# A change to a kernel

A Trainium2 kernel in raw Bass. Each change is traced through the code before it is run; then its result is given, and at the end why.

## The inputs

From the reference program:

~~~python
D_MODEL = 1024
BATCH = 1
SEQ = 256
DEPTH = 1
DEC_BATCH = 8
DEC_SEQ = 4
PAST_LEN = 2048
PAGE_SIZE = 128
RW_HEADS = 8
RW_HEAD_DIM = 64
RW_WIDTH = RW_HEADS * RW_HEAD_DIM
DECAY_LORA = 64
ICLR_LORA = 64
GATE_LORA = 128
RW_PROJ = 3 * RW_WIDTH + DECAY_LORA + ICLR_LORA + GATE_LORA
GN_EPS = 64e-5
CONV_WIDTH = D_MODEL - RW_WIDTH
CONV_GROUPS = 8
CONV_K = 31
LN_EPS = 1e-5
MIX_WIDTH = RW_WIDTH + CONV_WIDTH
IN_PROJ = RW_PROJ + 2 * CONV_WIDTH
N_MEM = 256
X_HEADS = 4
X_HEAD_DIM = D_MODEL // X_HEADS
ATTN_SCALE = X_HEAD_DIM ** -0.5
N_EXPERTS = 32
TOP_K = 4
D_EXPERT = D_MODEL
SWIGLU_LIMIT = 7.0
SWIGLU_ALPHA = 1.702
NORM_EPS = 1e-5
kernel_name = "hybrid_rwkv7_conformer_memxattn_moe_step"
~~~

The reference program's inputs, by name, type and shape:

~~~text
x_prompt: float32 [1, 256, 1024]
x_sample: float32 [8, 4, 1024]
mem_prompt: float32 [1, 256, 1024]
state_shift: float32 [1, 8, 1792]
state_wkv: float32 [1, 8, 8, 64, 64]
state_conv: float32 [1, 8, 30, 512]
cache_mem_k: float32 [1, 8, 256, 4, 256]
cache_mem_v: float32 [1, 8, 256, 4, 256]
g_mix: float32 [1, 1024]
w_in: float32 [1, 1024, 2816]
mu_shift: float32 [1, 1792]
w0: float32 [1, 512]
w_decay_up: float32 [1, 64, 512]
a0: float32 [1, 512]
w_iclr_up: float32 [1, 64, 512]
w_glora_up: float32 [1, 128, 512]
k_k: float32 [1, 512]
k_a: float32 [1, 512]
r_k: float32 [1, 8, 64]
gn_g: float32 [1, 512]
gn_b: float32 [1, 512]
dw_w: float32 [1, 31, 512]
dw_b: float32 [1, 512]
cln_g: float32 [1, 512]
cln_b: float32 [1, 512]
w_out: float32 [1, 1024, 1024]
g_xattn: float32 [1, 1024]
g_mem: float32 [1, 1024]
w_q: float32 [1, 1024, 1024]
w_mk: float32 [1, 1024, 1024]
w_mv: float32 [1, 1024, 1024]
w_o: float32 [1, 1024, 1024]
g_moe: float32 [1, 1024]
w_router: float32 [1, 1024, 32]
b_router: float32 [1, 32]
w_moe_gate: float32 [1, 32, 1024, 1024]
b_moe_gate: float32 [1, 32, 1024]
w_moe_up: float32 [1, 32, 1024, 1024]
b_moe_up: float32 [1, 32, 1024]
w_moe_down: float32 [1, 32, 1024, 1024]
b_moe_down: float32 [1, 32, 1024]
g_final: float32 [1024]
~~~

## The kernel

This version passes the check below. Parts that the changes do not touch are left out, as marked.

~~~python
from contextlib import ExitStack
import concourse.bass as bass
from concourse import mybir
F32 = mybir.dt.float32
I32 = mybir.dt.int32
ALU = mybir.AluOpType
ACT = mybir.ActivationFunctionType
AX = mybir.AxisListType
P = 128
D = 1024
KT = D // P
SEQ = 256
NB, NT = 8, 4
TOK = SEQ + NB * NT
TT = 3
NE, TOPK = 32, 4
CAP = 64
ROUNDS = -(-TOK // CAP)
PAIRS = NE // 2
SLOTS = 6
RW = 14
CT = 4
# ... lines 23 to 27 left out
TW = NC * CH
MEM = 256
# ... lines 30 to 32 left out
W_IN_ORDER = (12, 13, 4, 5, 6, 7, 0, 1, 2, 3, 8, 9, 10, 11, 14, 18, 15, 19, 16, 20, 17, 21)
VEC = dict(g_mix=0, g_mem=8, g_x=16, g_moe=24, mu=32, w0=46, a0=50, k_k=54, k_a=58, r_k=62, gn_g=66, gn_b=70,
           dw_b=74, cln_g=78, cln_b=82, dw_w=86)
VECW = 86 + CT * TAPS
# ... lines 37 to 44 left out
FIRST_SLOT = 2
FRONT_FILLS = [sum(f[2] == i for f in FRONT) for i in range(SLOTS)]
def front_fill(name, part):
    at = [f[:2] for f in FRONT].index((name, part))
    slot = FRONT[at][2]
    return slot, sum(f[2] == slot for f in FRONT[:at])
def build(nc, A, O):
    with ExitStack() as ctx:
# ... lines 53 to 56 left out
        def part(base, at, *dims):
            n = 1
            for d in dims:
                n *= d
            a = base[:, at:at + n]
            names = "abcd"[:len(dims)]
            if len(dims) == 1:
                return a
            return a.rearrange(f"p ({' '.join(names)}) -> p {' '.join(names)}", **dict(zip(names, dims)))
        SLOT = 4 * D
        ring = sb("ring", [P, SLOTS * SLOT])
        scratch = ring[:, 2 * SLOT:]
        arena = sb("arena", [P, 23224])
        xT = sb("xT", [P, KT, TT * P])
        const = sb("const", [P, CONSTW])
        vec = sb("vec", [P, VECW])
# ... lines 73 to 76 left out
        def V(name, c=0):
            return vec[:, VEC[name] + c:VEC[name] + c + 1]
        ident, ones, mean64, istack = C("ident"), C("ones"), C("mean64"), C("istack")
# ... lines 80 to 86 left out
        hT = part(arena, 0, KT, TOK)
# ... lines 88 to 91 left out
        mix = part(arena, 8448, KT, TOK)
# ... lines 93 to 99 left out
        gate = part(arena, 18104, CT, TW)
        QR = part(arena, 19384, CT, NC, 3 * CH)
        lora_wa = part(arena, 19384, 512)
        lora_g = part(arena, 19384 + 512, 512)
        shift_in = part(arena, 19384 + 1024, RW, NB)
        tlora = part(arena, 19384 + 1152, 2, TW)
        q = part(arena, 19384, KT, TOK)
        probs = part(arena, 12984, 8, MEM)
        probsT = part(arena, 15032, 2, 8, P)
        osam = part(arena, 17080, MEM)
        ssam = part(arena, 10752, NB, MEM)
        ssamT = part(arena, 2304, 2 * NB, P)
        rs_mem = tmp2[:, 0, 0:MEM]
        x_tok = part(arena, 0, TT, D)
        h_tok = part(arena, 3072, TT, D)
        g_row = arena[:, 6144:7168]
        gf_row = arena[:, 7168:8192]
# ... lines 117 to 119 left out
        b_gate = arena[0:NE, 10752:11776]
        b_up = arena[0:NE, 11776:12800]
        b_down = arena[0:NE, 12800:13824]
# ... lines 123 to 129 left out
        combT = arena[0:NE, 18304:18688]
        one_e = part(arena, 18688, 2, CAP)[0:NE]
        w_r = part(arena, 18816, KT, NE)
        b_r = arena[:, 19072:19104]
# ... lines 134 to 136 left out
        tie = part(arena, 19320, TT, NE)
        tiecum = part(arena, 19416, TT, NE)
        mask = part(arena, 19512, TT, NE)
        comb = part(arena, 19608, TT, NE + 2)
        pos = part(arena, 19710, TT, NE + 2)
        zero = arena[:, 19812:19844]
        need = arena[:, 19844:19847]
# ... lines 144 to 149 stand in the diff
        y = x_tok
        before, iota, valid = C("before"), C("iota"), C("valid")
        pext = part(scratch, 0, RW, PEXT)
        z = part(scratch, 4160, RW, TW)
# ... lines 154 to 178 left out
        t1 = part(scratch, 10240, CT, TW)
# ... lines 180 to 182 left out
            return QBp[:, n, :, :] if n < NC - 1 else bt[:, :, 0:P]
        ps = ctx.enter_context(nc.psum_tensor("ps", [P, 8, 512], F32))
        psX = ps[:, 0:2, :].rearrange("p b f -> p (b f)")
        psY = ps[:, 2:4, :].rearrange("p b f -> p (b f)")
# ... lines 187 to 201 stand in the diff
        slot_in = [sem(f"slot_in{i}") for i in range(SLOTS)]
        slot_free = [sem(f"slot_free{i}") for i in range(SLOTS)]
        block = ctx.enter_context(nc.Block())
        def counted(eng):
            n = {}
            def tell(name, ins, wait=True):
                ins.then_inc(S[name], 1)
                n[name] = n.get(name, 0) + 1
                if wait:
                    eng.wait_ge(S[name], n[name])
# ... lines 212 to 220 left out
        def _(sp):
            sp.dma_start(xT[:, :, :], A["xT"]).then_inc(S["x_in"], 16)
            sp.dma_start(const[:, :], A["const"]).then_inc(S["const_in"], 16)
            sp.dma_start(vec[:, :], A["vec"]).then_inc(S["const_in"], 16)
            sp.dma_start(memT, A["memT"]).then_inc(S["mem_in"], 16)
            sp.dma_start(shift_in, A["shift"]).then_inc(S["shift_ld"], 16)
            def fill(name, n, *waits):
                i, _ = front_fill(name, n)
                for s, v in waits:
                    sp.wait_ge(S[s], v)
                src = A[name][n]
                dst = part(ring, i * SLOT, src.shape[1])
                sp.dma_start(dst, src).then_inc(slot_in[i], 16)
            fill("w_in", 0)
            fill("w_in", 1)
            sp.dma_start(lora_wa, A["lora_wa"]).then_inc(S["lora_in"], 16)
            sp.dma_start(lora_g, A["lora_g"]).then_inc(S["lora_in"], 16)
            for c in range(CT):
                sp.dma_start(ext[:, c, TAPS - 1 + SEQ:].rearrange("p (b t) -> p b t", b=NB)[:, :, 0:TAPS - 1],
                             A["conv"][:, c, :, :]).then_inc(S["ext_ld"], 16)
            for n in range(2, 6):
                fill("w_in", n, ("p_ps", 4 * (n - 1)))
            fill("w_mk", 0, ("p_ps", 20))
            fill("w_mk", 1, ("p_ps", 22))
            fill("w_mv", 0, ("mk_ps", 4))
            sp.wait_ge(S["z_ps"], INV)
            sp.dma_start(S0s, A["states"]).then_inc(S["state_ld"], 16)
# ... lines 248 to 254 stand in the diff
            fill("cache_k", 1)
            fill("cache_k", 2, ("wout_ps", 4))
            fill("cache_k", 3, ("wout_ps", 8))
            fill("cache_v", 0, ("q_ps", 4))
            fill("cache_v", 1, ("q_ps", 8))
            fill("cache_v", 2, ("sk_ps", 1))
            fill("cache_v", 3, ("sk_ps", 2))
            fill("w_o", 0, ("sk_ps", 3))
# ... lines 263 to 271 stand in the diff
            def experts(q, s, first):
                for n, (w, p) in enumerate(MATRICES):
                    for c in range(2):
                        i = (FIRST_SLOT + 2 * n + c) % SLOTS
                        if first and n < 3:
                            sem_, val = last_front[i]
                            sp.wait_ge(S[sem_], val)
                        else:
                            sp.wait_ge(slot_free[i], 2 * s + n // 3)
                        src = w[bass.ds(2 * q + p, 1), c * 512:(c + 1) * 512, :]
                        sp.dma_start(part(ring, i * SLOT, 4, D), src.rearrange("a (k p) f -> p (a k) f", p=P)).then_inc(slot_in[i], 16)
# ... lines 283 to 285 left out
            sp.wait_ge(S["route_ready"], 1)
# ... lines 287 to 291 left out
            for j in range(TT):
                sp.wait_ge(S["out_ready"], j + 1)
                sp.dma_start(O["y"][:, j, :], h_tok[:, j, :]).then_inc(S["out_sent"], 16)
            sp.wait_ge(S["out_sent"], 16 * TT)
            sp.wait_ge(S["osent"], 16 * 3)
            sp.wait_ge(S["conv_sent"], 16 * 9)
            sp.wait_ge(S["state_sent"], 16)
# ... lines 299 to 306 left out
        def _(pool):
# ... lines 308 to 317 left out
            pool.wait_ge(S["shift_ld"], 16)
# ... lines 319 to 331 left out
            for c in range(CT):
                pool.dma_start(O["conv"][:, c, 0, :], ext[:, c, SEQ:SEQ + TAPS - 1]).then_inc(S["conv_sent"], 16)
                pool.dma_start(O["conv"][:, c, 1:, :],
                               ext[:, c, TAPS - 1 + SEQ:].rearrange("p (b t) -> p b t", b=NB)[:, :, NT:]).then_inc(S["conv_sent"], 16)
# ... lines 336 to 345 left out
            pool.wait_ge(S["s0_out"], NC - 1)
            pool.dma_start(O["state_p"], S0T).then_inc(S["state_sent"], 16)
            pool.wait_ge(S["mv_out"], 4)
# ... lines 349 to 355 stand in the diff
        @block.tensor
        def _(pe):
            readers = {}
            def take(*banks):
                for b in banks:
                    for s, v in readers.pop(b, []):
# ... lines 362 to 368 stand in the diff
                    b = banks[(first + m) % len(banks)]
# ... lines 370 to 378 stand in the diff
                take(bank)
                for k in range(KT):
                    last = mm(ps[:, bank, 0:w], ones, src[:, k, :], k == 0, k == KT - 1)
                last.then_inc(S["sum_ps"], 1)
# ... lines 383 to 396 stand in the diff
                take(c)
                mm(ps[:, c, 0:TW], lora_wa[0:64, c * P:(c + 1) * P], tlora[0:64, 0, :]).then_inc(S["lora_ps"], 1)
            for c in range(CT):
                take(4 + c)
                mm(ps[:, 4 + c, 0:TW], lora_wa[64:P, c * P:(c + 1) * P], z[64:P, 12, :]).then_inc(S["lora_ps"], 1)
            for c in range(CT):
                pe.wait_ge(S["sw_done"], c + 1)
                mm(ps[:, c, 0:TW], lora_g[:, c * P:(c + 1) * P], tlora[:, 1, :]).then_inc(S["lora_ps"], 1)
                readers[c] = [("g_done", c + 1)]
                readers[4 + c] = [("a_done", c + 1)]
            pe.wait_ge(S["sq_done"], 3)
# ... lines 408 to 411 left out
            last.then_inc(S["sum_ps"], 1)
            def mem_piece(i):
                if i < 16:
                    m, first, steps = i // 2, 4 * (i % 2), 4
# ... lines 416 to 418 left out
                    out, done, reader = ps[:, b, 0:MEM], "mk_ps", ("mk_out", m + 1)
                else:
                    m, first, steps = (i - 16) // 4, 2 * (i % 4), 2
                    b = 4 + (m + 2) % 4
                    slot_i, f = front_fill("w_mv", m // 2)
                    out, done, reader = ps[:, b, :], "mv_ps", ("mv_out", m + 1)
                if first == 0:
                    pe.wait_ge(slot_in[slot_i], 16 * (f + 1))
# ... lines 427 to 432 left out
                if first + steps == KT:
                    last.then_inc(S[done], 1)
                    readers[b] = [reader]
            pe.wait_ge(S["mem_h"], KT)
# ... lines 437 to 443 left out
            last.then_inc(S["sum_ps"], 1)
# ... lines 445 to 529 left out
            for n in range(NC - 1):
                pe.wait_ge(S["s0_out"], n) if n else pe.wait_ge(S["lt_copied"], 3)
                W, Y = (lambda o, c: ps[o, 0, c * CH:(c + 1) * CH]), (lambda o, c: ps[o, 2, c * P:(c + 1) * P])
                heads(lambda c, h, o, *at: mm(W(o, c), QK[o, n, c, 0:CH], Vtok[o, n, c, :], *at),
                      lambda c, h, o, *at: mm(W(o, c), QR[o, c, n, 0:CH], S0T[o, c, :], *at)).then_inc(S["ws_ps"], 1)
                mem_piece(12 + 5 * n)
                pe.wait_ge(S["ws_out"], n + 1)
                heads(lambda c, h, o, *at: mm(ps[o, 1, c * CH:(c + 1) * CH], XT[o, n, c, o], Wsb[o, c, :])).then_inc(S["u_ps"], 1)
# ... lines 538 to 541 left out
                heads(lambda c, h, o, *at: mm(Y(o, c), S0T[o, c, :], QR[o, c, n, CH:3 * CH], *at),
                      lambda c, h, o, *at: mm(Y(o, c), Vtok[o, n, c, :], QK[o, n, c, CH:3 * CH], *at),
                      lambda c, h, o, *at: mm(Y(o, c), Usb[o, c, :], QB(n)[o, c, :], *at)).then_inc(S["ys_ps"], 1)
                mem_piece(14 + 5 * n)
                pe.wait_ge(S["s_out"], n + 1)
                heads(lambda c, h, o, *at: mm(ps[o, 3, c * CH:(c + 1) * CH], Ssb[o, c, :], ident[o, o])).then_inc(S["st_ps"], 1)
                mem_piece(15 + 5 * n)
                mem_piece(16 + 5 * n)
            pe.wait_ge(S["state_ld"], 16)
# ... lines 551 to 560 left out
            heads(lambda c, h, o, *at: mm(ps[o, 0, c * CH:(c + 1) * CH], QK[o, n, c, 0:CH], Vtok[o, n, c, :])).then_inc(S["ws_ps"], 1)
            pe.wait_ge(S["ws_out"], NC)
            heads(lambda c, h, o, *at: mm(ps[o, 1, c * CH:(c + 1) * CH], XT[o, n, c, o], Wsb[o, c, :])).then_inc(S["u_ps"], 1)
# ... lines 564 to 575 left out
            last.then_inc(S["sum_ps"], 1)
# ... lines 577 to 585 left out
            last.then_inc(S["sum_ps"], 1)
            pe.wait_ge(S["yc"], 1)
            pe.wait_ge(S["sq_done"], 4)
            for c in range(CT):
                last = mm(ps[:, 0, 0:TOK], ones, t1[:, c, 0:TOK], c == 0, c == CT - 1)
            last.then_inc(S["sum_ps"], 1)
            pe.wait_ge(S["snew"], 1)
            pe.wait_ge(S["sq_done"], 5)
# ... lines 594 to 606 stand in the diff
                h, t = u // 2, u % 2
                for k in range(2):
                    last = mm(ps[:, h, t * MEM:(t + 1) * MEM], q[:, 2 * h + k, t * P:(t + 1) * P], memK[:, 2 * h + k, :], k == 0, k == 1)
            last.then_inc(S["s_ps"], 1)
            for n in range(4):
                i, f = front_fill("cache_k", n)
                keys = part(ring, i * SLOT, 2, KT, MEM)
                pe.wait_ge(slot_in[i], 16 * (f + 1))
                for b in range(2):
                    for k in range(2):
                        for h in range(XH):
                            last = mm(ps[32 * h:32 * h + 32, 4 + n, b * MEM:(b + 1) * MEM], q[:, 2 * h + k, SEQ:TOK],
                                      keys[:, b, 2 * h + k, :], k == 0, k == 1)
                last.then_inc(S["sk_ps"], 1)
            pe.wait_ge(S["s_norm"], 1)
            for t in range(2):
                for m in range(2):
# ... lines 624 to 634 stand in the diff
                    for m in range(2):
# ... lines 636 to 641 stand in the diff
                vals = part(ring, i * SLOT, 2, 2, D)
                pe.wait_ge(slot_in[i], 16 * (f + 1))
                for j in range(4):
                    for h in range(XH):
                        last = mm(ps[32 * h:32 * h + 32, 4, 0:MEM], ssamT[:, 4 * n + j, 32 * h:32 * h + 32],
                                  vals[:, j // 2, j % 2, h * MEM:(h + 1) * MEM], n == 0 and j == 0, n == 3 and j == 3)
                last.then_inc(S["sv_ps"], 1)
            pe.wait_ge(S["so_out"], 1)
            for d in range(2):
                last = nc.tensor.transpose(ps[:, 5, d * P:(d + 1) * P], osam[:, d * P:(d + 1) * P], ident)
# ... lines 652 to 673 stand in the diff
                    nc.tensor.matmul(psG[:, j * NE:(j + 1) * NE], ones if i < j else before, mask[:, i, :],
                                     start=(i == 0), stop=(i == j))
            for i in range(TT):
# ... lines 677 to 697 stand in the diff
                    i = (FIRST_SLOT + slots + k // 4) % SLOTS
                    if k % 4 == 0:
                        pe.wait_ge(slot_in[i], 16 * (fill + 1 + FRONT_FILLS[i]))
                    for h in range(2):
                        last = nc.tensor.matmul(ps[CAP * h:CAP * h + CAP, :], lhs(k), part(ring, i * SLOT, 4, D)[:, k % 4, h * 512:(h + 1) * 512],
                                                start=(k == 0), stop=(k == KT - 1 and bias is None), skip_group_check=True)
                    if k % 4 == 3:
                        last.then_inc(slot_free[i], 1)
                if bias is not None:
                    for h in range(2):
                        last = nc.tensor.matmul(ps[CAP * h:CAP * h + CAP, :], bias[0], bias[1][:, h * 512:(h + 1) * 512],
                                                start=False, stop=True, skip_group_check=True)
                    last.then_inc(S[done], 1)
            def step(r, q, s):
                def in_xe(p):
                    return lambda k: xe[:, k, p, :]
                def in_hT(k):
                    return hexT[:, k % 4, k // 4, :]
                def turn_hid(st):
                    pe.wait_ge(S["hid_ready"], st + 1)
# ... lines 718 to 720 left out
                    pe.wait_ge(S["hT_ready"], st + 1)
                def scatter(p):
                    pe.wait_ge(S["ye_ready"], 2 * s + p + 1)
                    for j in range(TT):
                        t = 3 * p + j
                        if t >= 2:
                            pe.wait_ge(S["y_added"], 6 * s + 3 + t - 1)
# ... lines 728 to 733 left out
                pe.wait_ge(S["y_added"], 6 * s + 2)
# ... lines 735 to 739 left out
                pe.wait_ge(S["y_added"], 6 * s + 3)
                for p in range(2):
                    for j in range(TT):
                        last = nc.tensor.transpose(psY[:, p * 512 + j * P:p * 512 + (j + 1) * P],
                                                   wpick[:, j, p, :, :].rearrange("t a c -> t (a c)"), ident)
                last.then_inc(S["wpickT_done"], 1)
                pe.wait_ge(S["one_ready"], s + 1)
                pe.wait_ge(S["xe_ready"], s + 1)
                product(psG, in_xe(0), 0, 2 * s, (one_e[:, 0, :], b_gate), "gate_done")
                product(psU, in_xe(0), 2, 2 * s, (one_e[:, 0, :], b_up), "up_done")
# ... lines 750 to 761 stand in the diff
        def _(act):
            a = nc.scalar
            tell = counted(act)
            def copy(out, in_, scale=1.0):
                return a.activation(out, in_, ACT.Copy, scale=scale)
            act.wait_ge(S["x_in"], 16)
            tell("sq_done", a.activation(mix, xT[:, :, 0:TOK], ACT.Square), False)
            act.wait_ge(S["mem_in"], 16)
            tell("sq_done", a.activation(part(arena, 4352, KT, MEM), memT, ACT.Square), False)
            def inv_root(need, out, in_, scale, eps_at=None):
                act.wait_ge(*need)
                bias = 0.0 if eps_at is None else eps[:, eps_at:eps_at + 1]
                tell("log", a.activation(out, in_, ACT.Ln, scale=scale, bias=bias))
                tell("root", a.activation(out, out, ACT.Exp, scale=-0.5), False)
# ... lines 776 to 778 left out
            for i, c in enumerate(W_IN_ORDER[:RW]):
                act.wait_ge(S["p_ps"], i + 1)
# ... lines 781 to 787 left out
            for j in range(CT):
                act.wait_ge(S["p_ps"], RW + 2 * j + 2)
                if j >= 2:
                    act.wait_ge(S["u_done"], 2 * (j - 1))
                else:
                    act.wait_ge(S["mem_h"], KT)
                tell("convgate", a.activation(tmp2[:, j % 2, 0:TOK], ps[:, (RW + 2 * j + 1) % 8, 0:TOK], ACT.Sigmoid), False)
            for c in range(CT):
                act.wait_ge(S["lora_ps"], c + 1)
                if c == 0:
                    act.wait_ge(S["const_in"], 32)
# ... lines 799 to 824 left out
            for n in range(NC):
                act.wait_ge(S["tok_ps"], n + 1)
                src = ps[:, 4 + n % 2, :].rearrange("p (w c j) -> p w c j", w=2, c=CT)
# ... lines 828 to 859 left out
            tell("sq_done", a.activation(t1[:, :, 0:TOK], mix[:, CT:, :], ACT.Square), False)
            act.wait_ge(S["yc"], 1)
            tell("sq_done", a.activation(tsq[:, :, 0:TOK], yT[:, :, 0:TOK], ACT.Square), False)
            inv_root((S["sum_ps"], 7), rs[:, :], ps[:, 0, 0:TOK], 1.0 / (CT * P), 0)
# ... lines 864 to 871 stand in the diff
                tell("q_out", copy(q[:, m, :], ps[:, m, 0:TOK]), False)
            act.wait_ge(S["s_max"], 1)
# ... lines 874 to 887 stand in the diff
            for d in range(2):
# ... lines 889 to 907 stand in the diff
                act.wait_ge(S["disp_done"], s + 1)
                nc.scalar.activation(xe[:, :, :, :].rearrange("p k a c -> p (k a c)"), psX, ACT.Copy).then_inc(S["xe_ready"], 1)
                act.wait_ge(S["wpickT_done"], s + 1)
                nc.scalar.activation(gT[:, :, :], psY.rearrange("p (a t) -> p a t", a=2)[:, :, 0:TT * P], ACT.Copy).then_inc(S["gT_ready"], 1)
                for p in range(2):
                    st = 2 * s + p
                    act.wait_ge(S["g_ready"], st + 1)
# ... lines 915 to 928 stand in the diff
            tell = counted(dve)
            def tt(out, x, y, op):
                return v.tensor_tensor(out, x, y, op)
            def stt(out, x, s, y, o0, o1):
                return v.scalar_tensor_tensor(out, x, s, y, o0, o1)
            def link(ins):
                tell("dve_c", ins)
            MUL, ADD, SUB = ALU.mult, ALU.add, ALU.subtract
            dve.wait_ge(S["const_in"], 32)
            dve.wait_ge(S["x_in"], 16)
            def norm(n, src, out, rs, w, g, done):
                dve.wait_ge(S["root"], n)
# ... lines 941 to 943 left out
            dve.wait_ge(S["h_done"], KT)
# ... lines 945 to 965 left out
            dve.wait_ge(S["ext_ld"], 64)
# ... lines 967 to 977 left out
            dve.wait_ge(S["sum_ps"], 3)
            tell("kk_max", v.tensor_scalar(tmp, ps[:, 4:8, 0:TW], 64.0, 1e-24, MUL, ALU.max), False)
# ... lines 980 to 984 left out
            dve.wait_ge(S["root"], 3)
# ... lines 986 to 1016 left out
            dve.wait_ge(S["sum_ps"], 4)
            tell("mix_b", stt(mix[:, 0:CT, :], ps[:, 4:8, 0:TOK], 64.0, z[:, 8:12, 0:TOK], MUL, MUL))
            conv(1, 2)
            for n in range(NC):
                keep = C("causal" if n < NC - 1 else "causal_s").unsqueeze(1).broadcast_to([P, CT, P])
                dve.wait_ge(S["cm_ps"], 2 * n + 1)
                src = ps[:, 2 * (n % 2), :].rearrange("p (c t) -> p c t", c=CT)
# ... lines 1024 to 1075 left out
            tt(Wsb.rearrange("p c i -> p (c i)"), ps[:, 0, 0:256], WY.rearrange("p c i -> p (c i)"), ADD).then_inc(S["ws_out"], 1)
# ... lines 1077 to 1089 left out
            cv = mix[:, CT:, :]
            dve.wait_ge(S["sum_ps"], 5)
            link(v.tensor_scalar(rs[:, :], ps[:, 1, 0:TOK], 1.0 / (CT * P), None, MUL))
            tell("cc", tt(cv, cv, rsb, SUB))
            y0 = yT[:, :, 0:TOK]
            dve.wait_ge(S["sum_ps"], 6)
# ... lines 1096 to 1098 left out
            tell("snew", tt(S0f, S0f, ps[:, 4:8, :], ADD))
            S0c = S0s.rearrange("p c b i -> p (c b) i")
            tell("snew", tt(S0c, S0c, PCs[:, :, :].rearrange("p c b -> p (c b)").unsqueeze(2).broadcast_to([P, CT * NB, CH]), MUL), False)
            dve.wait_ge(S["root"], 4)
            link(tt(cv, cv, rsb, MUL))
            for c in range(CT):
# ... lines 1105 to 1121 stand in the diff
            dve.wait_ge(S["s_exp"], 8)
            link(v.reciprocal(asum[:, 0:8], asum[:, 0:8]))
            tell("s_norm", tt(probs, probs, asum[:, 0:8].unsqueeze(2).broadcast_to([P, 8, MEM]), MUL))
            dve.wait_ge(S["sk_ps"], 4)
            dve.wait_ge(S["conv_sent"], 16 * 9)
            link(tt(ssam, ps[:, 4:8, :].rearrange("p n (b m) -> p (n b) m", b=2),
                              C("not_sample").unsqueeze(2).broadcast_to([P, NB, MEM]), ADD))
            flat_s = ssam.rearrange("p b m -> p (b m)")
            link(v.tensor_reduce(amax[:, 8:9], flat_s, AX.X, ALU.max))
            tell("ss_max", v.tensor_scalar(amax[:, 8:9], amax[:, 8:9], -1.0 / 16, None, MUL))
            dve.wait_ge(S["ss_exp"], 1)
            link(v.reciprocal(asum[:, 8:9], asum[:, 8:9]))
            tell("ss_norm", v.tensor_scalar(flat_s, flat_s, asum[:, 8:9], None, MUL))
            for m in range(KT):
# ... lines 1136 to 1146 stand in the diff
                nc.vector.scalar_tensor_tensor(logit[:, j, :], psT[:, j * NE:(j + 1) * NE], rstd[:, j:j + 1], b_r,
                                               ALU.mult, ALU.add).then_inc(S["dve_m"], 1)
            link.n += 3
            dve.wait_ge(S["dve_m"], link.n)
# ... lines 1151 to 1154 left out
            nc.vector.tensor_scalar(ntop, top8[:, :, 0], -1.0, None, ALU.mult).then_inc(S["max_done"], 1)
# ... lines 1156 to 1160 left out
            nc.vector.tensor_reduce(need, over[:, :, :], AX.X, ALU.add).then_inc(S["dve_m"], 1)
            dve.wait_ge(S["pool_c"], 1)
            for j in range(TT):
                nc.vector.tensor_tensor_scan(tiecum[:, j, :], zero, tie[:, j, :], 0.0, ALU.mult, ALU.add).then_inc(S["dve_m"], 1)
            link.n += 4
            dve.wait_ge(S["dve_m"], link.n)
            link(nc.vector.tensor_scalar(need, need, -1.0, 4.0, ALU.mult, ALU.add))
            for j in range(TT):
                link(nc.vector.scalar_tensor_tensor(tie[:, j, :], tiecum[:, j, :], need[:, j:j + 1], tie[:, j, :], ALU.is_le, ALU.mult))
# ... lines 1170 to 1182 stand in the diff
            nc.vector.tensor_scalar(pos[:, :, 0:NE], pos[:, :, 0:NE], CAP - 1.0, None, ALU.add).then_inc(S["dve_m"], 1)
            nc.vector.tensor_reduce(load, psG[:, TT * NE:(TT + 1) * NE], AX.X, ALU.max).then_inc(S["dve_m"], 1)
# ... lines 1185 to 1197 stand in the diff
            PICKS, LINKS = 2, 4
            per_round = (PAIRS + 1) * PICKS + PAIRS * LINKS
            def make_pick(q, link):
                for p in range(2):
                    nc.vector.tensor_tensor(pick[:, :, p, :], iota[:, 0:CAP].unsqueeze(1).broadcast_to([P, TT, CAP]),
                                            pos[:, :, bass.ds(2 * q + p, 1)].broadcast_to([P, TT, CAP]), ALU.is_equal).then_inc(S["dve_m"], 1)
# ... lines 1204 to 1210 left out
            def next_round(r):
                nc.vector.tensor_scalar(pos[:, :, 0:NE], pos[:, :, 0:NE], -float(CAP), None, ALU.add).then_inc(S["round_pos"], 1)
                dve.wait_ge(S["round_pos"], r + 1)
                make_pick(0, Chain(dve, S["dve_m"], base + r * per_round))
            def step(r, q, s):
# ... lines 1216 to 1219 left out
                def gate(p):
                    dve.wait_ge(S["gate_done"], 2 * s + p + 1)
                    nc.vector.tensor_scalar(gmin, psG, 7.0, None, ALU.min).then_inc(S["g_ready"], 1)
                def swiglu(p):
# ... lines 1224 to 1228 left out
                    nc.vector.tensor_tensor(hid, ug, sig, ALU.mult).then_inc(S["hid_ready"], 1)
# ... lines 1230 to 1235 left out
                for t in range(2 * TT):
                    dve.wait_ge(S["scat_done"], 6 * s + t + 1)
                    nc.vector.tensor_tensor(y[:, t % TT, :], y[:, t % TT, :], psP[t % 2][:, :], ALU.add).then_inc(S["y_added"], 1)
            rounds(dve, n, step, next_round)
            nc.vector.tensor_copy(load, load_i[:, :]).then_inc(S["fin_ssq"], 1)
            dve.wait_ge(S["root"], 8)
            for j in range(TT):
                nc.vector.scalar_tensor_tensor(h_tok[:, j, :], y[:, j, :], rstd[:, j:j + 1], gf_row, ALU.mult, ALU.mult).then_inc(S["out_ready"], 1)
# ... lines 1244 to 1268 left out
def kernel(**inputs):
# ... lines 1270 to 1278 left out
    xT = np.zeros((P, KT, TT * P), f)
    xT[:, :, 0:TOK] = np.concatenate([a["x_prompt"][0], a["x_sample"].reshape(-1, D)]).T.reshape(KT, P, TOK).transpose(1, 0, 2)
    w_in = a["w_in"][0].reshape(KT, P, -1, P)
    w_in = w_in[:, :, list(W_IN_ORDER), :]
    fills = [w_in[:, :, 4 * n:4 * n + 4, :].transpose(1, 0, 2, 3).reshape(P, -1) for n in range(6)]
    vec = np.concatenate([cols(a[n][0]) for n in ("g_mix", "g_mem", "g_xattn", "g_moe", "mu_shift", "w0", "a0", "k_k", "k_a")]
# ... lines 1285 to 1305 left out
    A, feed = {}, {}
    for k, v in arr.items():
        v = np.ascontiguousarray(v)
        feed["in_" + k] = v
        A[k] = nc.dram_tensor("in_" + k, v.shape, F32, kind="ExternalInput").ap()
# ... lines 1311 to 1319 left out
    sp = r["out_state_p"].reshape(2, CH, CT, CH).transpose(2, 0, 3, 1).reshape(1, 2 * CT, CH, CH)
# ... lines 1321 to 1325 left out
~~~

## The check

Each version is built for the chip and then run in the instruction-level simulator with its race detector on. The run must end, and the outputs must be finite and agree with the reference within bounds. A version can fail by a data race, a semaphore race, a deadlock, NaN or inf, wrong values, a read of memory that it has not written, or a refusal by the build. The simulator fills memory that was never written with NaN and refuses most reads of bytes that still belong to an earlier tile. The race detector takes semaphore waits and drains, with what follows from them, as order. Queue order serves between TensorE's matmuls and transposes, except in the row-tile case below; on another engine it does not order a compute instruction's write after an earlier compute instruction's read, whatever the distance. It also counts as data races, when nothing orders them, two engines on one PSUM bank and 32-partition quadrant, reads included; two matmuls from different row tiles of one tiling mode into one bank and quadrant; and two Pool instructions in which different Q7 cores both read or both write the same 16 partitions, the cores being counted from each operand's start partition. A wait on an engine's compute instruction covers its earlier compute instructions. Most reads of SBUF or PSUM bytes last written under another tensor's name are refused, padding included.

## Change 1, to the kernel above

~~~diff
--- before.py
+++ after.py
@@ -144,6 +144,7 @@
         esum = arena[:, 19847:19850]
         ntop = arena[:, 19850:19853]
         ssq = arena[:, 19853:19856]
+        sqx = part(arena, 20152, KT, TT * P)
         rstd = ssq
         load = arena[:, 19856:19857]
         load_i = sb("load_i", [P, 1], I32)
@@ -187,15 +188,15 @@
         psG, psU, psD, psT = (ps[:, b, :] for b in (4, 5, 6, 7))
         psP = [psX, psY]
         INV = NC + (len(LEVELS) - 1) * (NC - 1)
-        NAMES = """sum_ps x_in const_in mem_in lora_in shift_ld ext_ld state_ld sq_done log root kk_max h_done mem_h
+        NAMES = """router_in wr_ready xsq down_done sum_ps x_in const_in mem_in lora_in shift_ld ext_ld state_ld sq_done log root kk_max h_done mem_h
             pool_i p_ps p_out z_done convgate u_done tl lora_ps sw_done a_done g_done kk_done scan cumex exps pc_done
             mk_ps mk_out mv_ps mv_out prep mix_b v_ps v_out cm_ps cm_out tok_ps tok_out lt_copied x0t x0_ps x0_out
             m_ready z_ps z_out xz_ps x_add xt_ps xt_out ws_ps ws_out u_ps u_out ys_ps s_out y_out st_ps s0_out
             sf_ps wf um_ready sd_ps snew yc cc cnorm csig mix_done
             conv wout_ps xres q_ps q_out s_ps s_max s_exp s_norm pt_ps pt_out o_ps o_out
             sk_ps ss_max ss_exp ss_norm st2_ps st2_out sv_ps so_out so_ps oT_out wo_ps xres2 osent conv_sent state_sent dve_c
-            small_in xt_done xt_out2 ssq_done xg_done logit_ps max_done exp_done mask_done pos_ps
-            comb_done combT_ps combT_out ydown_ps route_ready h_ready
+            small_in xt_done xt_out2 ssq_done logit_ps max_done exp_done mask_done pos_ps
+            route_ready
             pick_ready disp_done xe_ready one_ready gate_done g_ready sig_ready up_done wpickT_done gT_ready hid_ready hT_done hT_ready
             ye_ready scat_done y_added fin_ssq out_ready out_sent round_pos pool_c dve_m""".split()
         S = {n: sem(n) for n in NAMES}
@@ -248,7 +249,10 @@
             fill("w_mv", 1, ("mk_ps", 8))
             fill("w_out", 0, ("mv_ps", 2))
             fill("w_out", 1, ("mv_ps", 4))
-            fill("w_q", 0, ("mix_done", 1))
+            sp.wait_ge(S["mix_done"], 2)
+            sp.dma_start(w_r, A["w_router"]).then_inc(S["router_in"], 16)
+            sp.dma_start(b_r, A["b_router"].broadcast_to([P, NE])).then_inc(S["router_in"], 16)
+            fill("w_q", 0)
             fill("w_q", 1, ("osent", 16 * 3))
             fill("cache_k", 0)
             sp.wait_ge(S["state_sent"], 16)
@@ -263,9 +267,9 @@
             fill("w_o", 1, ("sk_ps", 4))
             sp.wait_ge(S["oT_out"], 1)
             sp.wait_ge(S["o_out"], 1)
-            for dst, name in ((g_row, "g_moe_row"), (gf_row, "g_final_row"), (b_r, "b_router")):
+            for dst, name in ((g_row, "g_moe_row"), (gf_row, "g_final_row")):
                 sp.dma_start(dst, A[name].broadcast_to([P, dst.shape[1]])).then_inc(S["small_in"], 16)
-            for dst, name in ((w_r, "w_router"), (b_gate, "b_gate"), (b_up, "b_up"), (b_down, "b_down")):
+            for dst, name in ((b_gate, "b_gate"), (b_up, "b_up"), (b_down, "b_down")):
                 sp.dma_start(dst, A[name]).then_inc(S["small_in"], 16)
             MATRICES = ((A["w_gate"], 0), (A["w_up"], 0), (A["w_gate"], 1), (A["w_down"], 0), (A["w_up"], 1), (A["w_down"], 1))
             last_front = [("wo_ps", 4), ("wo_ps", 8)] + [("sv_ps", n + 1) for n in range(4)]
@@ -349,7 +353,7 @@
             pool.dma_start(O["mem_v"], memV).then_inc(S["osent"], 16)
             pool.wait_ge(S["snew"], 2)
             pool.dma_start(O["state_s"], S0s).then_inc(S["osent"], 16)
-            pool.wait_ge(S["xres2"], KT)
+            pool.wait_ge(S["xres2"], 1)
             g.memset(zero, 1.0)
             g.memset(pos[:, :, NE:NE + 2], -1.0)
             tell("pool_c", g.memset(comb[:, :, NE:NE + 2], 0.0), False)
@@ -362,7 +366,7 @@
                         pe.wait_ge(S[s], v)
             def mm(out, lhsT, rhs, start=True, stop=True):
                 return nc.tensor.matmul(out, lhsT, rhs, start=start, stop=stop)
-            def linear(name, n, src, width, banks, done, first, reader, tiles=4):
+            def linear(name, n, src, width, banks, done, first, reader, tiles=4, steps=None, after=None):
                 i, f = front_fill(name, n)
                 pe.wait_ge(slot_in[i], 16 * (f + 1))
                 for m in range(tiles):
@@ -370,9 +374,13 @@
                     take(b)
                     w = part(ring, i * SLOT, KT, 128 * tiles)
                     for k in range(KT):
+                        if steps and n == 0 and m == 0:
+                            pe.wait_ge(S[steps[0]], steps[1] + k)
                         last = mm(ps[:, b, 0:width], w[:, k, m * P:(m + 1) * P], src[:, k, 0:width], k == 0, k == KT - 1)
                     last.then_inc(S[done], 1)
                     readers[b] = [reader(first + m)]
+                    if after:
+                        after(first + m)
             pe.wait_ge(S["const_in"], 32)
             def squares(n, src, w, bank):
                 pe.wait_ge(S["sq_done"], n)
@@ -383,14 +391,13 @@
                 readers[bank] = [("root", n)]
             squares(1, mix, TOK, 0)
             squares(2, part(arena, 4352, KT, MEM), MEM, 1)
-            pe.wait_ge(S["h_done"], KT)
             def p_reader(i):
                 c = W_IN_ORDER[i]
                 if c < RW:
                     return "p_out", 2 * (i + 1)
                 return "u_done", 2 * ((i - RW) // 2 + 1)
             for n in range(6):
-                linear("w_in", n, hT, TOK, range(8), "p_ps", 4 * n, p_reader, 4 if n < 5 else 2)
+                linear("w_in", n, hT, TOK, range(8), "p_ps", 4 * n, p_reader, 4 if n < 5 else 2, steps=("h_done", 1))
             pe.wait_ge(S["lora_in"], 32)
             pe.wait_ge(S["tl"], 2)
             for c in range(CT):
@@ -594,13 +601,27 @@
             for c in range(CT):
                 last = mm(ps[:, 4 + c, 0:TOK], mean64, tsq[:, c, 0:TOK])
             last.then_inc(S["sum_ps"], 1)
-            pe.wait_ge(S["mix_done"], 1)
+            pe.wait_ge(S["root"], 5)
+            for part_, ks in enumerate((range(CT, KT), range(CT))):
+                pe.wait_ge(S["mix_done"], part_ + 1)
+                for m in range(KT):
+                    i, f = front_fill("w_out", m // 4)
+                    pe.wait_ge(slot_in[i], 16 * (f + 1))
+                    for k in ks:
+                        last = mm(ps[:, m, 0:TOK], part(ring, i * SLOT, KT, 512)[:, k, m % 4 * P:(m % 4 + 1) * P],
+                                  mix[:, k, 0:TOK], k == CT, k == CT - 1)
+                    if part_:
+                        last.then_inc(S["wout_ps"], 1)
+            for m in range(KT):
+                readers[m] = [("xres", m + 1)]
+            take(0)
+            for k in range(KT):
+                pe.wait_ge(S["sq_done"], 6 + k)
+                last = mm(ps[:, 0, 0:TOK], ones, mix[:, k, :], k == 0, k == KT - 1)
+            last.then_inc(S["sum_ps"], 1)
+            readers[0] = [("root", 6)]
             for n in range(2):
-                linear("w_out", n, mix, TOK, range(8), "wout_ps", 4 * n, lambda m: ("xres", m + 1))
-            squares(6, mix, TOK, 0)
-            pe.wait_ge(S["h_done"], 2 * KT)
-            for n in range(2):
-                linear("w_q", n, hT, TOK, range(8), "q_ps", 4 * n, lambda m: ("q_out", m + 1))
+                linear("w_q", n, hT, TOK, range(8), "q_ps", 4 * n, lambda m: ("q_out", m + 1), steps=("h_done", KT + 1))
             pe.wait_ge(S["q_out"], 8)
             take(*range(8))
             for u in range(8):
@@ -624,11 +645,6 @@
                     for h in range(XH):
                         last = nc.tensor.transpose(ps[:, 2 * m + t, h * P:(h + 1) * P], probs[:, 2 * h + t, m * P:(m + 1) * P], ident)
             last.then_inc(S["pt_ps"], 1)
-            pe.wait_ge(S["ss_norm"], 1)
-            for j in range(2 * NB):
-                last = nc.tensor.transpose(ps[:, 4 + j // 4, (j % 4) * P:(j % 4 + 1) * P],
-                                           ssam.rearrange("p b m -> p (b m)")[:, j * P:(j + 1) * P], ident)
-            last.then_inc(S["st2_ps"], 1)
             pe.wait_ge(S["pt_out"], 1)
             for h in range(XH):
                 for d in range(2):
@@ -636,6 +652,11 @@
                         last = mm(ps[:, h, d * SEQ:(d + 1) * SEQ].rearrange("p (t a) -> p t a", t=2), memV[:, m, (2 * h + d) * P:(2 * h + d + 1) * P],
                                   probsT.rearrange("p m (t h) a -> p m h t a", t=2)[:, m, h, :, :], m == 0, m == 1)
             last.then_inc(S["o_ps"], 1)
+            pe.wait_ge(S["ss_norm"], 1)
+            for j in range(2 * NB):
+                last = nc.tensor.transpose(ps[:, 4 + j // 4, (j % 4) * P:(j % 4 + 1) * P],
+                                           ssam.rearrange("p b m -> p (b m)")[:, j * P:(j + 1) * P], ident)
+            last.then_inc(S["st2_ps"], 1)
             pe.wait_ge(S["st2_out"], 1)
             for n in range(4):
                 i, f = front_fill("cache_v", n)
@@ -652,22 +673,28 @@
             last.then_inc(S["so_ps"], 1)
             pe.wait_ge(S["o_out"], 1)
             pe.wait_ge(S["oT_out"], 1)
+            pe.wait_ge(S["router_in"], 32)
+            pe.wait_ge(S["wr_ready"], 1)
+            def route(k):
+                pe.wait_ge(S["xres2"], k + 1)
+                for j in range(TT):
+                    nc.tensor.matmul(psT[:, j * NE:(j + 1) * NE], xT[:, k, j * P:(j + 1) * P], w_r[:, k, :],
+                                     start=(k == 0 and j == 0), stop=(k == KT - 1), skip_group_check=True)
+                pe.wait_ge(S["xsq"], k + 1)
+                for j in range(TT):
+                    last = nc.tensor.matmul(psT[:, TT * NE + j:TT * NE + j + 1], sqx[:, k, j * P:(j + 1) * P], ones[:, 0:1],
+                                            start=False, stop=(k == KT - 1), skip_group_check=True)
+                return last
             for n in range(2):
-                linear("w_o", n, mix, TOK, range(8), "wo_ps", 4 * n, lambda m: ("xres2", m + 1))
-            pe.wait_ge(S["xres2"], KT)
+                linear("w_o", n, mix, TOK, range(6), "wo_ps", 4 * n, lambda m: ("xres2", m + 1),
+                       after=lambda m: route(m - 1) if m else None)
+            route(KT - 1).then_inc(S["logit_ps"], 1)
             for j in range(TT):
                 if j == 2:
                     pe.wait_ge(S["xt_out2"], 1)
                 for k in range(KT):
                     last = nc.tensor.transpose(psP[j % 2][:, k * P:(k + 1) * P], xT[:, k, j * P:(j + 1) * P], ident)
                 last.then_inc(S["xt_done"], 1)
-            pe.wait_ge(S["xg_done"], 1)
-            pe.wait_ge(S["small_in"], 16 * 7)
-            for j in range(TT):
-                for k in range(KT):
-                    last = nc.tensor.matmul(psT[:, j * NE:(j + 1) * NE], xT[:, k, j * P:(j + 1) * P], w_r[:, k, :],
-                                            start=(k == 0), stop=(k == KT - 1))
-            last.then_inc(S["logit_ps"], 1)
             pe.wait_ge(S["mask_done"], 1)
             for j in range(TT):
                 for i in range(j + 1):
@@ -677,21 +704,8 @@
                 last = nc.tensor.matmul(psG[:, TT * NE:(TT + 1) * NE], ones, mask[:, i, :],
                                         start=(i == 0), stop=(i == TT - 1))
             last.then_inc(S["pos_ps"], 1)
-            pe.wait_ge(S["comb_done"], 1)
-            for j in range(TT):
-                last = nc.tensor.transpose(psU[0:NE, j * P:(j + 1) * P], comb[:, j, 0:NE], ident)
-            last.then_inc(S["combT_ps"], 1)
-            pe.wait_ge(S["combT_out"], 1)
-            pe.wait_ge(S["xt_out2"], 3)
-            for j in range(TT):
-                if j == 2:
-                    pe.wait_ge(S["y_added"], 1)
-                for n in range(2):
-                    last = nc.tensor.matmul(psP[j % 2][:, n * 512:(n + 1) * 512], combT[:, j * P:(j + 1) * P],
-                                            b_down[:, n * 512:(n + 1) * 512], start=True, stop=True)
-                last.then_inc(S["ydown_ps"], 1)
+            pe.wait_ge(S["small_in"], 16 * 5)
             pe.wait_ge(S["route_ready"], 1)
-            pe.wait_ge(S["h_ready"], 3)
             n = pe.value_load(load_i[0:1, 0:1], min_val=0, max_val=TOK)
             def product(ps, lhs, slots, fill, bias=None, done=None):
                 for k in range(KT):
@@ -750,12 +764,12 @@
                 pe.wait_ge(S["g_ready"], 2 * s + 1)
                 product(psG, in_xe(1), 4, 2 * s, (one_e[:, 1, :], b_gate), "gate_done")
                 turn_hid(2 * s)
-                product(psD, in_hT, 0, 2 * s + 1)
+                product(psD, in_hT, 0, 2 * s + 1, (one_e[:, 0, :], b_down), "down_done")
                 product(psU, in_xe(1), 2, 2 * s + 1, (one_e[:, 1, :], b_up), "up_done")
                 pe.wait_ge(S["gT_ready"], s + 1)
                 scatter(0)
                 turn_hid(2 * s + 1)
-                product(psD, in_hT, 4, 2 * s + 1)
+                product(psD, in_hT, 4, 2 * s + 1, (one_e[:, 1, :], b_down), "down_done")
                 scatter(1)
             rounds(pe, n, step)
         @block.scalar
@@ -864,8 +878,9 @@
             inv_root((S["sum_ps"], 8), t2[:, :, 0:TOK], ps[:, 4:8, 0:TOK], 1.0, 1)
             act.wait_ge(S["cnorm"], CT)
             tell("csig", a.activation(t1[:, :, 0:TOK], mix[:, CT:, :], ACT.Sigmoid), False)
-            act.wait_ge(S["xres"], KT)
-            tell("sq_done", a.activation(mix, xT[:, :, 0:TOK], ACT.Square), False)
+            for m in range(KT):
+                act.wait_ge(S["xres"], m + 1)
+                tell("sq_done", a.activation(mix[:, m, :], xT[:, m, 0:TOK], ACT.Square), False)
             inv_root((S["sum_ps"], 9), rs[:, :], ps[:, 0, 0:TOK], 1.0 / D, 0)
             for m in range(KT):
                 act.wait_ge(S["q_ps"], m + 1)
@@ -874,14 +889,14 @@
             for u in range(8):
                 tell("s_exp", a.activation(probs[:, u, :], ps[:, u // 2, (u % 2) * MEM:(u % 2 + 1) * MEM], ACT.Exp,
                                            scale=1.0 / 16, bias=amax[:, u:u + 1], accum_out=asum[:, u:u + 1]), False)
+            act.wait_ge(S["pt_ps"], 1)
+            tell("pt_out", copy(probsT.rearrange("p m u a -> p (m u a)"), ps[:, 0:4, :].rearrange("p b f -> p (b f)")), False)
             act.wait_ge(S["ss_max"], 1)
             tell("ss_exp", a.activation(ssam, ssam, ACT.Exp, scale=1.0 / 16, bias=amax[:, 8:9], accum_out=asum[:, 8:9]), False)
-            act.wait_ge(S["pt_ps"], 1)
-            tell("pt_out", copy(probsT.rearrange("p m u a -> p (m u a)"), ps[:, 0:4, :].rearrange("p b f -> p (b f)")), False)
+            act.wait_ge(S["o_ps"], 1)
+            tell("o_out", copy(mix[:, :, 0:SEQ], ps[:, 0:4, :].rearrange("p h (d t) -> p (h d) t", d=2)), False)
             act.wait_ge(S["st2_ps"], 1)
             tell("st2_out", copy(ssamT.rearrange("p j a -> p (j a)"), ps[:, 4:8, :].rearrange("p b f -> p (b f)")), False)
-            act.wait_ge(S["o_ps"], 1)
-            tell("o_out", copy(mix[:, :, 0:SEQ], ps[:, 0:4, :].rearrange("p h (d t) -> p (h d) t", d=2)), False)
             act.wait_ge(S["sv_ps"], 4)
             tell("so_out", copy(osam, ps[:, 4, 0:MEM]), False)
             act.wait_ge(S["so_ps"], 1)
@@ -889,19 +904,16 @@
                 last = copy(mix.rearrange("p (h d) t -> p h d t", d=2)[:, :, d, SEQ:TOK],
                             ps[:, 5, d * P:(d + 1) * P].rearrange("p (h t) -> p h t", h=XH))
             tell("oT_out", last, False)
+            for m in range(KT):
+                act.wait_ge(S["xres2"], m + 1)
+                tell("xsq", a.activation(sqx[:, m, :], xT[:, m, :], ACT.Square), False)
+            inv_root((S["logit_ps"], 1), rstd, psT[:, TT * NE:TT * NE + TT], 1.0 / D, 0)
             for j in range(TT):
                 act.wait_ge(S["xt_done"], j + 1)
                 nc.scalar.activation(x_tok[:, j, :], psP[j % 2][:, :], ACT.Copy).then_inc(S["xt_out2"], 1)
-            act.wait_ge(S["xt_out2"], 3)
-            for j in range(TT):
-                nc.scalar.activation(h_tok[:, j, :], x_tok[:, j, :], ACT.Square,
-                                     accum_out=ssq[:, j:j + 1]).then_inc(S["ssq_done"], 1)
-            inv_root((S["ssq_done"], 3), ssq, ssq, 1.0 / D, 0)
             act.wait_ge(S["max_done"], 1)
             for j in range(TT):
                 nc.scalar.activation(comb[:, j, 0:NE], logit[:, j, :], ACT.Exp, bias=ntop[:, j:j + 1]).then_inc(S["exp_done"], 1)
-            act.wait_ge(S["combT_ps"], 1)
-            nc.scalar.activation(combT[:, :], psU[0:NE, 0:TT * P], ACT.Copy).then_inc(S["combT_out"], 1)
             act.wait_ge(S["route_ready"], 1)
             n = act.value_load(load_i[0:1, 0:1], min_val=0, max_val=TOK)
             def step(r, q, s):
@@ -915,14 +927,14 @@
                     nc.scalar.activation(sig, gmin, ACT.Sigmoid, scale=1.702).then_inc(S["sig_ready"], 1)
                     act.wait_ge(S["hT_done"], st + 1)
                     nc.scalar.activation(hexT.rearrange("p a b c -> p (a b c)"), psT, ACT.Copy).then_inc(S["hT_ready"], 1)
-                    act.wait_ge(slot_free[(FIRST_SLOT + 1 + 4 * p) % SLOTS], 2 * s + 2)
+                    act.wait_ge(S["down_done"], st + 1)
                     nc.scalar.activation(ye, psD, ACT.Copy).then_inc(S["ye_ready"], 1)
             rounds(act, n, step)
             act.wait_ge(S["fin_ssq"], 1)
             for j in range(TT):
                 nc.scalar.activation(h_tok[:, j, :], y[:, j, :], ACT.Square,
                                      accum_out=ssq[:, j:j + 1]).then_inc(S["ssq_done"], 1)
-            inv_root((S["ssq_done"], 6), ssq, ssq, 1.0 / D, 0)
+            inv_root((S["ssq_done"], 3), ssq, ssq, 1.0 / D, 0)
         @block.vector
         def _(dve):
             v = nc.vector
@@ -1105,17 +1117,19 @@
                 tell("cnorm", v.tensor_scalar(cv[:, c, :], cv[:, c, :], V("cln_g", c), V("cln_b", c), MUL, ADD), c == CT - 1)
             dve.wait_ge(S["root"], 5)
             link(tt(y0, y0, t2[:, :, 0:TOK], MUL))
+            dve.wait_ge(S["csig"], 1)
+            tell("mix_done", tt(cv, cv, t1[:, :, 0:TOK], MUL), False)
             for c in range(CT):
                 last = v.tensor_scalar(y0[:, c, :], y0[:, c, :], V("gn_g", c), V("gn_b", c), MUL, ADD)
             link(last)
             link(tt(y0, y0, mix[:, 0:CT, :], ADD))
-            link(tt(mix[:, 0:CT, :], y0, gate[:, :, 0:TOK], MUL))
-            dve.wait_ge(S["csig"], 1)
-            tell("mix_done", tt(cv, cv, t1[:, :, 0:TOK], MUL))
+            tell("mix_done", tt(mix[:, 0:CT, :], y0, gate[:, :, 0:TOK], MUL))
             for m in range(KT):
                 dve.wait_ge(S["wout_ps"], m + 1)
                 tell("xres", tt(xT[:, m, 0:TOK], xT[:, m, 0:TOK], ps[:, m, 0:TOK], ADD))
             norm(6, xT, hT, rs[:, :], TOK, "g_x", "h_done")
+            dve.wait_ge(S["router_in"], 32)
+            tell("wr_ready", tt(w_r, w_r, vec[:, VEC["g_moe"]:VEC["g_moe"] + KT].unsqueeze(2).broadcast_to([P, KT, NE]), MUL), False)
             dve.wait_ge(S["s_ps"], 1)
             link(v.tensor_reduce(amax[:, 0:8], ps[:, 0:4, :].rearrange("p h (t m) -> p (h t) m", t=2), AX.X, ALU.max))
             tell("s_max", v.tensor_scalar(amax[:, 0:8], amax[:, 0:8], -1.0 / 16, None, MUL))
@@ -1136,11 +1150,6 @@
                 dve.wait_ge(S["wo_ps"], m + 1)
                 tell("xres2", tt(xT[:, m, 0:TOK], xT[:, m, 0:TOK], ps[:, m, 0:TOK], ADD), False)
             link = Chain(dve, S["dve_m"])
-            dve.wait_ge(S["xres2"], KT)
-            dve.wait_ge(S["xt_done"], 3)
-            for k in range(KT):
-                last = nc.vector.tensor_scalar(xT[:, k, :], xT[:, k, :], V("g_moe", k), None, ALU.mult)
-            last.then_inc(S["xg_done"], 1)
             dve.wait_ge(S["root"], 7)
             dve.wait_ge(S["logit_ps"], 1)
             for j in range(TT):
@@ -1170,13 +1179,17 @@
             link(nc.vector.tensor_tensor(mask[:, :, :], over[:, :, :], tie[:, :, :], ALU.add))
             nc.vector.tensor_tensor(mask[:, :, :], mask[:, :, :], valid.unsqueeze(2).broadcast_to([P, TT, NE]), ALU.mult).then_inc(S["mask_done"], 1)
             dve.wait_ge(S["mask_done"], 1)
+            dve.wait_ge(S["xt_out2"], 3)
+            dve.wait_ge(S["small_in"], 16 * 5)
+            for j in range(TT):
+                nc.vector.scalar_tensor_tensor(h_tok[:, j, :], x_tok[:, j, :], rstd[:, j:j + 1], g_row,
+                                               ALU.mult, ALU.mult).then_inc(S["y_added"], 1)
             dve.wait_ge(S["exp_done"], 3)
             link(nc.vector.tensor_tensor(comb[:, :, 0:NE], comb[:, :, 0:NE], mask[:, :, :], ALU.mult))
             link(nc.vector.tensor_reduce(esum, comb[:, :, 0:NE], AX.X, ALU.add))
             link(nc.vector.tensor_scalar(esum, esum, 1e-30, None, ALU.max))
             link(nc.vector.reciprocal(esum, esum))
-            nc.vector.tensor_tensor(comb[:, :, 0:NE], comb[:, :, 0:NE], esum.unsqueeze(2).broadcast_to([P, TT, NE]), ALU.mult).then_inc(S["comb_done"], 1)
-            dve.wait_ge(S["comb_done"], 1)
+            link(nc.vector.tensor_tensor(comb[:, :, 0:NE], comb[:, :, 0:NE], esum.unsqueeze(2).broadcast_to([P, TT, NE]), ALU.mult))
             dve.wait_ge(S["pos_ps"], 1)
             link(nc.vector.scalar_tensor_tensor(pos[:, :, 0:NE], psG[:, 0:TT * NE].rearrange("p (j e) -> p j e", e=NE), 1.0,
                                            mask[:, :, :], ALU.add, ALU.mult))
@@ -1185,13 +1198,6 @@
             link.n += 2
             dve.wait_ge(S["dve_m"], link.n)
             nc.vector.tensor_copy(load_i[:, :], load).then_inc(S["route_ready"], 1)
-            for j in range(TT):
-                nc.vector.scalar_tensor_tensor(h_tok[:, j, :], x_tok[:, j, :], rstd[:, j:j + 1], g_row,
-                                               ALU.mult, ALU.mult).then_inc(S["h_ready"], 1)
-            dve.wait_ge(S["h_ready"], 3)
-            for j in range(TT):
-                dve.wait_ge(S["ydown_ps"], j + 1)
-                nc.vector.tensor_tensor(y[:, j, :], x_tok[:, j, :], psP[j % 2][:, :], ALU.add).then_inc(S["y_added"], 1)
             dve.wait_ge(S["route_ready"], 1)
             n = dve.value_load(load_i[0:1, 0:1], min_val=0, max_val=TOK)
             base = link.n
~~~

### Trace

1. Hunks in order.
 - `sqx`: new name on arena 20152..23224.
 - NAMES: adds router_in, wr_ready, xsq, down_done; drops six names.
 - SP: `w_r` and `b_r` load early, after `mix_done` 2; `small_in` becomes five loads.
 - Pool: waits `xres2` 1 instead of 8.
 - `linear`: gains `steps` and `after`.
 - PE w_in: waits for `h_done` per k.
 - PE w_out: two passes over banks 0..7; the sum of squares waits for `sq_done` per k into bank 0; w_q waits per k.
 - PE attention: st2 transposes move after the o products.
 - PE w_o: banks `range(6)`, with `route` into bank 7 (`psT`).
 - PE tail: the b_down products via `combT` go; b_down becomes a bias of the down products.
 - ACT: squares per m into `mix[:, m, :]`; pt/o copies move; `xsq`, `rstd` from PSUM; `ye` waits `down_done`.
 - DVE: `mix_done` told twice, `w_r` scaled, `h_tok` moved and told as `y_added`.

2. Does `sqx` fit, and are its bytes free? 20152 + 8*384 = 23224, exactly the arena width. It overlaps `q` (19384..21688) and `QR` (up to 23224 if TW is 320). ACT writes it after `xres2` 1, which needs `wo_ps` 1, and PE had read `q` well before that. Closed by `act.wait_ge(S["xres2"], m + 1)`.

3. Early `w_r` (18816..19072) and `b_r` (19072..19104) lie over `gate` (18104..19384). The last printed read of `gate` is `tt(mix[:, 0:CT, :], y0, gate..., MUL)`, the second `mix_done`. SP waits for 2, so that read is done. PE waits for `router_in` 32 and `wr_ready` 1; DVE waits for `router_in` 32 before scaling, which also covers its later read of `b_r`.

4. The counts. `sq_done` is 5 after `tsq`, then 6..13 for the eight squares; PE waits `6 + k`, which fits. `sum_ps` goes up once, to 9, and ACT waits for `(S["sum_ps"], 9)`. `small_in` is 2 + 3 = 5 loads, waited for as 80. `ssq_done` now counts only the final three, and the wait is 3. All agree.

5. w_out, first pass. The groups for m = 0..7 open in banks 0..7 with `k == CT` as start, k = 4..7. The second pass uses k = 0..3 and stops at k = 3. One group is open per bank, so no `first_mm` clears another group's bits; the Trainium skill's PSUM page limits the clearing to the bank. The banks' earlier readers: `root` 5 covers ACT, and `mix_done` 1 covers the DVE reads before it. The first pass is sound.

6. w_out, second pass. For m = 0 PE reads `mix[:, 0..3, 0:TOK]` and raises `wout_ps` to 1. For m = 1 it reads the same four rows of `mix`, and so on up to m = 7. Every output tile reads all of `mix[:, 0:CT]`. Who writes `mix` next, and after what?

7. ACT now runs `for m in range(KT): act.wait_ge(S["xres"], m + 1)` and then `a.activation(mix[:, m, :], xT[:, m, 0:TOK], ACT.Square)`.
 - First trip: `xres` 1 is told by DVE after `dve.wait_ge(S["wout_ps"], 1)`, so it shows only that PE has finished m = 0. ACT then writes `mix[:, 0, :]`. PE has seven tiles still to do, each with `mix[:, 0, 0:TOK]` as moving operand at k = 0.
 - Middle trip: `xres` 4 lets ACT write `mix[:, 3, :]`, while PE tiles m = 4..7 read k = 3.
 - Last trips: rows 4..7 need `xres` 5..8. PE read those rows only in the first pass, before any `wout_ps`, so these are ordered.

8. Could another wait hold ACT back? Before the loop, ACT does `inv_root` with `sum_ps` 8, waits for `cnorm` CT, and writes `csig`. All of these precede `mix_done` 1. PE between tiles waits only for `slot_in`, which does not wait for ACT. The removed `act.wait_ge(S["xres"], KT)` was the line that put the write after all eight tiles. So ACT's writes of `mix[:, 0..3]` and PE's reads for tiles m = 1..7 have no order between them. They are SBUF accesses on two engines: a data race. In time, PE might also take squared values into the sums.

9. w_o banks. `banks[(first + m) % len(banks)]` with six banks puts m = 6 in bank 0 and m = 7 in bank 1. DVE still reads `ps[:, m, 0:TOK]`, so m = 6 reads bank 6 and m = 7 reads bank 7. Bank 6 holds the old st2 transposes: finite, but wrong. Bank 7 is `psT`. After tile 7, PE runs `route(6)`, whose first writes into `psT` wait only for `xres2` 7. DVE's m = 7 read waits only for `wo_ps` 8. That is a second unordered pair, a PSUM bank conflict under the Trainium skill's rule on bank and quadrant, and rows 6 and 7 of `xT` come out wrong as well.

10. The rest of the tail. `rstd` is read from bank 7 by ACT, and DVE waits for `root` 7 before its own `psT` reads, so those two do not meet. `h_tok` row 2 is not covered by `y_added` 2 at s = 0, but PE waited for `route_ready`, which DVE tells after all three writes. `ye` waits for `down_done` st + 1, told once per down product. `product` tells `done` only with a bias, which both down calls now pass. `b_down` and the other biases are covered by `small_in` 80 on PE.

11. Weighing. The build meets only legal operands: fp32, `ones[:, 0:1]` as an N = 1 moving operand, and ACT and DVE on PSUM. No deadlock shows: each new wait has an earlier producer. The first fault in the run is ACT's write of `mix[:, 0, :]` against PE's w_out tiles m = 1..7, unordered on every schedule. The bank 6/7 mismatch comes later and would give wrong values and another race. The forecast is a data race on `mix`.

Verdict before the run: it fails with a data race (chance of passing: 2 in 100).

### Result

The version failed with a data race.

~~~text
RaceCondition: Single-core race (core 0)
WRITE(arena) without proper synchronization with prior op READ(arena) which is PE instruction #1113, but this WRITE is only synchronized with PE instructions through #1104.
Prior Instruction I-1757 :  PE Matmult wait:S[slot_in0]>=96 out=[dt.float32@ps_set+1536:[[4096, 128], [1, 288]]] in=[dt.float32@arena_set+8448:[[23224, 128], [1, 288]], dt.float32@ring_set+384:[[24576, 128], [1, 128]]] start_tensor_calc=False stop_tensor_calc=False tile_size=(128, 128) tile_position=(0, 0) 
Current Instruction I-2809 : ACT Activation wait:S[xres]>=1 out=[dt.float32@arena_set+8448:[[23224, 128], [1, 288]]] in=[dt.float32@xT_set:[[3072, 128], [1, 288]], 0, 1, 0] func=ActivationFunctionType.Square  update:S[sq_done]++1
~~~

## Trying a fix

Steps 6 to 8 found this fault: ACT I-2809 squares tile 0 into `arena` column 8448, row 0 of `mix`, after `xres` 1, while PE #1113 (I-1757) of the second w_out pass still reads it; ACT covers PE only through #1104. The squares need bytes outside `mix`, so `hT` takes them. Step 9's bank mismatch is mended too.

~~~diff
--- before.py
+++ after.py
@@ -618,5 +618,5 @@
             for k in range(KT):
                 pe.wait_ge(S["sq_done"], 6 + k)
-                last = mm(ps[:, 0, 0:TOK], ones, mix[:, k, :], k == 0, k == KT - 1)
+                last = mm(ps[:, 0, 0:TOK], ones, hT[:, k, :], k == 0, k == KT - 1)
             last.then_inc(S["sum_ps"], 1)
             readers[0] = [("root", 6)]
@@ -881,5 +881,5 @@
             for m in range(KT):
                 act.wait_ge(S["xres"], m + 1)
-                tell("sq_done", a.activation(mix[:, m, :], xT[:, m, 0:TOK], ACT.Square), False)
+                tell("sq_done", a.activation(hT[:, m, :], xT[:, m, 0:TOK], ACT.Square), False)
             inv_root((S["sum_ps"], 9), rs[:, :], ps[:, 0, 0:TOK], 1.0 / D, 0)
             for m in range(KT):
@@ -1149,5 +1149,5 @@
             for m in range(KT):
                 dve.wait_ge(S["wo_ps"], m + 1)
-                tell("xres2", tt(xT[:, m, 0:TOK], xT[:, m, 0:TOK], ps[:, m, 0:TOK], ADD), False)
+                tell("xres2", tt(xT[:, m, 0:TOK], xT[:, m, 0:TOK], ps[:, m % 6, 0:TOK], ADD), False)
             link = Chain(dve, S["dve_m"])
             dve.wait_ge(S["root"], 7)
~~~

`hT` at columns 0..2304 is apart from `mix`, and DVE rewrites it only after `root` 6, which follows the PE sum over the squares. Counts stay. With `m % 6`, tiles 6 and 7 are read from banks 0 and 1, leaving bank 7 to `route`. Risks: an earlier user of those `hT` bytes in left-out lines, a left-out tenant under `sqx`, and `one_e`, now read by the later down products while DVE may prepare the next pair. A pass is likelier than not. Chance of passing: 69 in 100.

The patched version passed the check.

The run confirms both mends: the squares pass through `hT`, and `m % 6` reads the banks that PE wrote. The patch cures the fault and keeps the per-tile squares beside the second `w_out` pass, giving up nothing of the change. No hunk was run alone, so the bank hunk is proven only with the rest, and the patched version was not run on a chip. The forecast's risks in left-out lines did not show.

## Why change 1 failed

The rule, from the message and the check: a wait on a PE compute instruction covers that one and earlier compute ones, not later ones. In the kernel before the change, `act.wait_ge(S["xres"], KT)` held the whole square back until all eight output tiles were done.

For the second fault the rule is that two engines on one PSUM bank and quadrant need an order, and a reader has to index the bank that was written.

A chip would be harmed: the Trainium skill's overview calls unsynchronised access to one memory a real hazard, and PE could multiply squares (not run).

The trace in hindsight. The forecast of the trace was right. Steps 6 and 7 decided it, and step 8 named the removed wait on `KT` that had covered the rest. Step 8's summary is too broad: ACT writes row r only after `xres` r + 1, so for r = 0..3 that write is unordered only against tiles r + 1 to 7. The write of row 1, for example, is ordered after tile 1.

Step 9's second fault is real by the code, though the failing run stopped before it. Tiles 6 and 7 were written to banks 0 and 1, while DVE read banks 6 and 7. The patched version does not have it. Its pass also supports the counts of step 4 and the bank reuse. Step 3 leaned on the last printed read of `gate`.

To carry over. When a wait for all output tiles is split into per-tile waits, check whether the bytes then overwritten are an input that the later tiles still read. When a bank list is shortened, check that the reader's bank index follows it.
